# A change to a kernel

A Trainium2 kernel in Tile. Each change is traced through the code before it is run; then its result is given, and at the end why.

## The inputs

From the reference program:

~~~python
D_MODEL = 2048
BATCH = 1
SEQ = 256
DEPTH = 1
ATTN_HEADS = 8
ATTN_HEAD_DIM = 128
ATTN_WIDTH = ATTN_HEADS * ATTN_HEAD_DIM
MOBA_BLOCK = 256
MOBA_TOPK = 3
MOBA_Q_CHUNK = 32
RWKV_HEAD_DIM = 64
RWKV_WIDTH = D_MODEL - ATTN_WIDTH
RWKV_HEADS = RWKV_WIDTH // RWKV_HEAD_DIM
DECAY_LORA = 96
AAA_LORA = 96
GATE_LORA = 256
RWKV_GN_EPS = RWKV_HEAD_DIM * 1e-5
PEER_HEADS = 8
PEER_NKEYS = 128
PEER_EXPERTS = PEER_NKEYS * PEER_NKEYS
PEER_DKEY = 256
PEER_HALF = PEER_DKEY // 2
PEER_TOPK = 16
PEER_TOK_CHUNK = 128
RMS_EPS = 1e-6
NEG = -1e30
RWKV_COLS = 3 * RWKV_WIDTH + DECAY_LORA + AAA_LORA + GATE_LORA
IN_COLS = 3 * ATTN_WIDTH + RWKV_COLS
kernel_name = "hymba_moba_rwkv7_peer_block"
_drawn_inputs = setup_inputs
def setup_inputs(seed: int = 0) -> dict:
    key = jax.random.key(seed)
    ks = jax.random.split(key, 22)
    f32 = jnp.float32
    nrm = lambda kk, shape, sc: jax.random.normal(kk, shape, f32) * sc
    L = DEPTH
    return {
        'x': nrm(ks[0], (BATCH, SEQ, D_MODEL), 1.0),
        'norm1_g': 1.0 + nrm(ks[1], (L, D_MODEL), 0.02),
        'w_in': nrm(ks[2], (L, D_MODEL, IN_COLS), D_MODEL ** -0.5),
        'rwkv_mu': jax.random.uniform(ks[3], (L, RWKV_COLS), f32),
        'rwkv_w0': jnp.tile(jnp.linspace(-6.0, -1.0, RWKV_HEAD_DIM, dtype=f32), RWKV_HEADS)[None]
                   + nrm(ks[4], (L, RWKV_WIDTH), 0.1),
        'rwkv_w2': nrm(ks[5], (L, DECAY_LORA, RWKV_WIDTH), 0.1 * DECAY_LORA ** -0.5),
        'rwkv_a0': nrm(ks[6], (L, RWKV_WIDTH), 0.5),
        'rwkv_a2': nrm(ks[7], (L, AAA_LORA, RWKV_WIDTH), AAA_LORA ** -0.5),
        'rwkv_g2': nrm(ks[8], (L, GATE_LORA, RWKV_WIDTH), GATE_LORA ** -0.5),
        'rwkv_k_k': 0.85 + nrm(ks[9], (L, RWKV_WIDTH), 0.02),
        'rwkv_k_a': 1.0 + nrm(ks[10], (L, RWKV_WIDTH), 0.02),
        'rwkv_r_k': nrm(ks[11], (L, RWKV_HEADS, RWKV_HEAD_DIM), 0.1),
        'rwkv_ln_g': 1.0 + nrm(ks[12], (L, RWKV_WIDTH), 0.02),
        'rwkv_ln_b': nrm(ks[13], (L, RWKV_WIDTH), 0.02),
        'w_out': nrm(ks[14], (L, ATTN_WIDTH + RWKV_WIDTH, D_MODEL), D_MODEL ** -0.5),
        'norm2_g': 1.0 + nrm(ks[15], (L, D_MODEL), 0.02),
        'peer_wq': nrm(ks[16], (L, D_MODEL, PEER_HEADS * PEER_DKEY), D_MODEL ** -0.5),
        'peer_sub_keys': nrm(ks[17], (L, PEER_HEADS, 2, PEER_NKEYS, PEER_HALF), PEER_HALF ** -0.5),
        'peer_u': nrm(ks[18], (L, PEER_EXPERTS, D_MODEL), D_MODEL ** -0.5),
        'peer_v': nrm(ks[19], (L, PEER_EXPERTS, D_MODEL), PEER_HEADS ** -0.5),
        'final_g': 1.0 + nrm(ks[20], (D_MODEL,), 0.02),
    }
def setup_inputs(seed=0):
    import zlib
    import numpy as np
    out = dict(_drawn_inputs(seed))
    spreads = {}
    factors = {'rwkv_w2': 7.986,
     'rwkv_k_k': 43.116,
     'rwkv_k_a': 3.342,
     'rwkv_ln_g': 9.62,
     'rwkv_ln_b': 17.092,
     'final_g': 23.649,
     'norm2_g': 10.425}
    for name, (base, spread) in spreads.items():
        noise = np.random.default_rng([zlib.crc32(name.encode()), seed]).standard_normal(out[name].shape)
        drawn = base * np.exp(spread * noise) if base else spread * noise
        out[name] = __import__('jax').numpy.asarray(drawn.astype(out[name].dtype))
    for name, factor in factors.items():
        out[name] = (out[name] * factor).astype(out[name].dtype)
    return out
~~~

## The kernel

This version passes the check below. Parts that the changes do not touch are left out, as marked.

~~~python
import math
from contextlib import ExitStack
import numpy as np
import concourse.bass as bass
import concourse.tile as tile
from concourse import mybir
from concourse._compat import with_exitstack
F32 = mybir.dt.float32
F32R = mybir.dt.float32r
BF16 = mybir.dt.bfloat16
I32 = mybir.dt.int32
U32 = mybir.dt.uint32
AF = mybir.ActivationFunctionType
ALU = mybir.AluOpType
AX = mybir.AxisListType
PSUM = bass.MemoryType.PSUM
DRAM = bass.MemoryType.DRAM
P = 128
S = 256
D = 2048
KT = D // P
HK = KT // 2
AH = 8
RJ = 8
CH = 64
NC = S // CH
LOR = 96
EPS = 1e-6
GN_EPS = 64 * 1e-5
CDEC = math.exp(-0.5)
NKEY = 128
TOPK = 16
NEXP = NKEY * NKEY
BIG = -1e30
C_N1, C_N2, C_NF = 0, 16, 32
C_MR, C_MK, C_MV, C_MW, C_MA, C_MG = 48, 56, 64, 72, 73, 74
C_W0, C_A0, C_KK, C_KA, C_RK, C_LG, C_LB = 76, 84, 92, 100, 108, 116, 124
NCOL = 132
K_ID, K_BO, K_ONE = 0, 128, 256
K_MSK = 384
K_LV = K_MSK + 320
K_M1T = K_LV + 6 * 128
K_HM = K_M1T + 128
K_RS = K_HM + 128
K_AL = K_RS + NC * (CH + 1)
K_IO = K_AL + 512
K_E = K_IO + 128
K_SU = K_E + 128
NK = K_SU + 128
C0, C1, MID, DN = 28, 28, 52, 2
B1, BM = C0 * 128, (C0 + C1) * 128
BT = BM + 128 * 128
ROW = 257
# ... lines 54 to 59 left out
    same = p[:, None] // 64 == p[None] // 64
# ... lines 61 to 82 left out
def col128(a):
    return np.asarray(a).reshape(-1, P).T
def blocks(w, width):
    n = w.shape[1] // width
    return np.ascontiguousarray(w.reshape(2, HK, P, n, width).transpose(3, 0, 2, 1, 4))
def pack(x, norm1_g, w_in, rwkv_mu, rwkv_w0, rwkv_w2, rwkv_a0, rwkv_a2, rwkv_g2,
         rwkv_k_k, rwkv_k_a, rwkv_r_k, rwkv_ln_g, rwkv_ln_b, w_out, norm2_g,
         peer_wq, peer_sub_keys, peer_u, peer_v, final_g):
    A = lambda a: np.asarray(a)
# ... lines 92 to 106 left out
    return {
        "x": np.ascontiguousarray(A(x)[0].reshape(S, KT, P).transpose(2, 1, 0)),
        "cols": cols,
        "consts": consts(),
        "w_lora": blocks(w[:, o + 3072:o + 3072 + 2 * LOR], LOR),
        "w_gate": blocks(w[:, o + 3072 + 2 * LOR:], P),
        "w_rkv": blocks(np.ascontiguousarray(rw.reshape(D, 3, RJ, P).transpose(0, 2, 1, 3)).reshape(D, -1), P),
        "w_qkv": blocks(np.ascontiguousarray(w[:, :o].reshape(D, 3, AH, P).transpose(0, 2, 1, 3)).reshape(D, -1), P),
        "w2": np.ascontiguousarray(A(rwkv_w2)[0]),
        "a2": np.ascontiguousarray(A(rwkv_a2)[0]),
# ... lines 117 to 119 left out
        "w_out": np.ascontiguousarray(A(w_out)[0].reshape(KT // 2, 2, P, 4, 512).transpose(3, 0, 2, 1, 4)),
        "wq": blocks(A(peer_wq)[0], P),
        "sk": np.ascontiguousarray(A(peer_sub_keys)[0].transpose(3, 0, 1, 2).reshape(P, 16, NKEY)),
        "u": np.ascontiguousarray(u.reshape(NKEY, NKEY, 2, HK, P).transpose(1, 2, 4, 3, 0)),
        "v": np.ascontiguousarray(A(peer_v)[0].reshape(NKEY, NKEY, D)),
    }
_INS = ["x", "cols", "consts", "w_lora", "w_gate", "w_rkv", "w_qkv", "w2", "a2", "g2",
        "x_rows", "final_g", "w_out", "wq", "sk", "u", "v"]
@with_exitstack
def block_kernel(ctx: ExitStack, tc: tile.TileContext, x, cols, consts, w_lora, w_gate, w_rkv, w_qkv,
                 w2, a2, g2, x_rows, final_g, w_out, wq, sk, u, v, out, dbg=None, stage=9):
    nc = tc.nc
    dbg = dbg or {}
    T = S
    BW = 8 * S
    SYNC = mybir.DependencyInfo(mybir.DependencyClass.Sync, mybir.DependencyReason.DATA)
    cp = ctx.enter_context(tc.tile_pool(name="cp", bufs=1))
    dp = ctx.enter_context(tc.tile_pool(name="dp", bufs=1, space=DRAM))
    raws = ctx.enter_context(tc.tile_pool(name="raws", bufs=3))
    spl = ctx.enter_context(tc.tile_pool(name="spl", bufs=2))
    mp = ctx.enter_context(tc.tile_pool(name="mp", bufs=1))
    gate_d = dp.tile([P, KT, BW], F32, name="gate_d")
    rows_d = dp.tile([BT + NEXP, ROW], F32, name="rows_d")
    h_d = dp.tile([S, D], F32, name="h_d")
    def cc(base, j=0):
        return cs[:, base + j:base + j + 1]
# ... lines 146 to 148 left out
    ORDER = [("r", 0), ("r", 1)] + [x for j in range(2, RJ) for x in (("r", j), ("a", j - 2))] + [("a", AH - 2), ("a", AH - 1)]
    blocks_ = [(w_gate, m) for m in range(2)]
    for what, n in ORDER:
        blocks_ += [((w_rkv if what == "r" else w_qkv), 3 * n + i) for i in range(3)]
    halves += [(w[m, i].rearrange("p k c -> p (k c)"), HK * P) for w, m in blocks_ for i in range(2)]
    KP = (4, 5, 6, 7, 0, 1, 2, 3)
# ... lines 155 to 160 left out
    def prefetch():
# ... lines 162 to 165 left out
        raw = raws.tile([P, HK * P], F32, tag="raw", name="raw")
# ... lines 167 to 170 left out
        else:
            hi = pool.tile([P, HK * P], F32R, tag="whi", name="whi")
            lo = pool.tile([P, HK * P], F32R, tag="wlo", name="wlo")
# ... lines 174 to 176 left out
    def half():
        while len(state["ready"]) < 2 and state["next"] < len(halves):
            prefetch()
        return state["ready"].pop(0)
    def gemm_half(ps, width, xh, xl, kts, first, last):
        hi, lo = half()
        for k, kt in enumerate(kts):
            a, b = hi[:, k * width:(k + 1) * width], lo[:, k * width:(k + 1) * width]
            nc.tensor.matmul(ps, a, xh(kt), start=first and k == 0, stop=False)
            nc.tensor.matmul(ps, a, xl(kt), start=False, stop=False)
            state["mm"] = nc.tensor.matmul(ps, b, xh(kt), start=False, stop=last and k == HK - 1)
            if k % 4 == 3:
                yield
    def together(pss, width, xh, xl):
        for i in range(2):
            for ps in pss:
                yield from gemm_half(ps, width, xh, xl, range(i * HK, (i + 1) * HK), i == 0, i == 1)
    def gemm(ps, width, xh, xl):
        for i in range(2):
            yield from gemm_half(ps, width, xh, xl, range(i * HK, (i + 1) * HK), i == 0, i == 1)
    def gemm_wide(ps, xk):
        for i in range(2):
            hi, lo = half()
            for k in range(HK):
                x_ = xk(i * HK + k)
                nc.tensor.matmul(ps.rearrange("p z t -> p (z t)"), hi[:, k * P:(k + 1) * P],
                                 x_.rearrange("p z t -> p (z t)"), start=i + k == 0, stop=False, skip_group_check=True)
                state["mm"] = nc.tensor.matmul(ps[:, 0, :], lo[:, k * P:(k + 1) * P], x_[:, 0, :], start=False,
                                               stop=i == 1 and k == HK - 1, skip_group_check=True)
                if k % 4 == 3:
                    yield
    def split(hi, lo, src):
        nc.scalar.activation(hi, src, AF.Copy)
        nc.vector.tensor_tensor(lo, src, hi.bitcast(F32), op=ALU.subtract)
    def split_scaled(hi, lo, src, col):
        nc.scalar.activation(hi, src, AF.Copy, scale=col)
        nc.vector.scalar_tensor_tensor(lo, src, col, hi.bitcast(F32), op0=ALU.mult, op1=ALU.subtract)
    TW = NC * (CH + 1)
    XB = 2
    RING = {"x": 4, "e": 12, "n": 6, "r": 3, "k": 3, "v": 3, "y": 2, "b": 2}
    def tmp(name, ring="e"):
        return w1.tile([P, TW], F32, tag="t" + ring, bufs=RING[ring], name=name)
    eps_t = cp.tile([P, 1], F32, name="eps_t")
    nc.vector.memset(eps_t, EPS)
    warm1 = cp.tile([P, 1], F32, name="warm1")
    nc.scalar.activation(warm1, eps_t, AF.Sqrt)
    cs = cp.tile([P, NCOL], F32, name="cs")
    nc.sync.dma_start(cs, cols)
    xT = mp.tile([P, KT, S], F32, tag="mh", name="xT")
    ml = mp.tile([P, KT, S], F32R, tag="ml", name="ml")
# ... lines 227 to 232 left out
    kb = cp.tile([P, 384], F32, name="kb")
    ident, bones, ones = kb[:, 0:128], kb[:, 128:256], kb[:, 256:384]
    xps = ExitStack()
    xp = xps.enter_context(tc.tile_pool(name="xp", bufs=1))
    ph1 = ExitStack()
    p1 = ph1.enter_context(tc.tile_pool(name="p1", bufs=1))
    w1 = ph1.enter_context(tc.tile_pool(name="w1", bufs=1))
    pps = ExitStack()
    pp = pps.enter_context(tc.tile_pool(name="pp", bufs=1, space=PSUM))
    BANKS = {"gm": 2, "mm": 1, "pw": 1, "px": 1, "pc": 1, "ch": 2}
    def bank(tag, shape=None):
        return pp.tile(shape or [P, S], F32, tag=tag, bufs=BANKS[tag], name="ps_" + tag)
    xh = xp.tile([P, KT, S], F32R, tag="xh", name="xh")
    xl = xp.tile([P, KT, S], F32R, tag="xl", name="xl")
    xhk, xlk = (lambda kt: xh[:, kt, :]), (lambda kt: xl[:, kt, :])
    rstd1 = p1.tile([P, S], F32, name="rstd1")
    for kt in range(KT):
        split_scaled(xh[:, kt, :], xl[:, kt, :], xT[:, kt, :], cc(C_N1, kt))
    def spread(dst, sums, make):
        ps = bank("mm")
        for t in range(2):
            r_ = make([P, 2])
            nc.vector.tensor_reduce(r_[:, 0:1], sums[t], axis=AX.X, op=ALU.add)
            nc.scalar.activation(r_[:, 0:1], r_[:, 0:1], AF.Sqrt, scale=1.0 / D, bias=eps_t)
            nc.vector.reciprocal(r_[:, 1:2], r_[:, 0:1])
            dg = make([P, P])
            nc.vector.tensor_scalar(dg, ident, r_[:, 1:2], None, op0=ALU.mult)
            yield
            nc.tensor.matmul(ps[:, t * P:(t + 1) * P], ones, dg, start=(t == 0), stop=(t == 1), skip_group_check=True)
        nc.scalar.activation(dst, ps, AF.Copy)
    for kt in range(KT):
        sq = rstd1 if kt == 0 else tmp("sq1")[:, :S]
        nc.gpsimd.tensor_tensor(sq, xT[:, kt, :], xT[:, kt, :], op=ALU.mult)
        if kt:
            nc.gpsimd.tensor_tensor(rstd1, rstd1, sq, op=ALU.add)
    def first_norm():
        ps = bank("mm")
        with tc.issue_after(state["mm"].ins):
            nc.tensor.matmul(ps, ones, rstd1, start=True, stop=True)
        sd1 = tmp("sd1", "x")[:, :S]
        nc.scalar.activation(sd1, ps, AF.Sqrt, scale=1.0 / D, bias=eps_t)
        nc.vector.reciprocal(rstd1, sd1)
    mh = mp.tile([P, KT, S], F32R, tag="mh", name="mh")
    kr = p1.tile([P, NK - 384], F32, name="kr")
    def kc(base, n):
        return kr[:, base - 384:base - 384 + n]
    bo64 = p1.tile([P, P], F32, name="bo64")
    gneps = p1.tile([P, 1], F32, name="gneps")
    nc.vector.memset(gneps, GN_EPS)
    lor = p1.tile([P, 4, S], F32, name="lor")
    zt = p1.tile([P, ROW], F32, name="zt")
    nc.gpsimd.memset(zt, 0.0)
    wms = [p1.tile([P, NC, P], F32, name=f"wm{i}") for i in range(1, 6)]
    for w in wms:
        nc.gpsimd.memset(w, 0.0)
    W = lambda name, shape, bufs=1: w1.tile(shape, F32, tag=name, bufs=bufs, name=name)
    def c4(t):
        return t.rearrange("p (c t) -> p c t", c=NC)
# ... lines 291 to 296 left out
    def bd(dst, src):
        nc.gpsimd.tensor_tensor(dst.rearrange("p c (h t) -> p c h t", h=2),
                                src.unsqueeze(2).to_broadcast([P, NC, 2, CH]), hm4, op=ALU.mult)
    def mixed(ps, width, mucol, dst):
        ext = tmp("ext", "x")[:, :S + 1]
        nc.gpsimd.memset(ext[:width, 0:1], 0.0)
        nc.vector.tensor_tensor(ext[:width, 1:], ps[:width], rstd1[:width], op=ALU.mult)
        df = tmp("df", "x")[:, :S]
        nc.gpsimd.tensor_tensor(df[:width], ext[:width, :S], ext[:width, 1:], op=ALU.subtract)
        nc.vector.scalar_tensor_tensor(dst, df[:width], mucol[:width], ext[:width, 1:], op0=ALU.mult, op1=ALU.add)
    def rwkv(j, r, k, vv):
        cols_j = slice(j * P, (j + 1) * P)
        while tokens["e"] < 1:
            yield
        tokens["e"] -= 1
        l2 = W("l2", [P, 2, P], 2)
        nc.gpsimd.dma_start(l2[:LOR, 0, :], w2[:, cols_j])
        nc.gpsimd.dma_start(l2[:LOR, 1, :], a2[:, cols_j])
        ps = bank("mm")
        nc.tensor.matmul(ps, l2[:LOR, 0, :], lor[:LOR, 0, :], start=True, stop=True)
        sg = tmp("sg").rearrange("p (c t) -> p c t", c=NC)
        nc.gpsimd.memset(sg[:, :, 0:1], 0.0)
        nc.scalar.activation(sg[:, :, 1:], c4(ps), AF.Sigmoid, bias=cc(C_W0, j))
        yield
# ... lines 321 to 350 left out
        nc.vector.scalar_tensor_tensor(k2, am, 1.0, k, op0=ALU.add, op1=ALU.mult)
        while tokens["m"] < 1:
            yield
        tokens["m"] -= 1
# ... lines 355 to 386 left out
        M = W("M", [P, NC, 320], 2)
# ... lines 388 to 398 left out
        XT = W("XT", [P, NC, 128], 2)
# ... lines 400 to 411 left out
        for i in range(1, 6):
            n = 1 << i
            nblk = P // (2 * n)
            lo_ = lambda t: t.rearrange("p c (b z i) -> p c b z i", z=2, i=n)[:, :, :, 0, :]
            hi_ = lambda t: t.rearrange("p c (b z i) -> p c b z i", z=2, i=n)[:, :, :, 1, :]
            o4 = lambda t: t.rearrange("p c (b i) -> p c b i", i=n)
            wm = wms[i - 1]
            X = W("X", [P, NC, 128], XB)
            nc.vector.transpose(X.rearrange("p c s -> p (c s)"), XT.rearrange("p c s -> p (c s)"))
            pw = bank("pw", [P, NC, CH])
            for c in range(NC):
                nc.tensor.matmul(o4(pw)[:, c], M[:, c, 0:128], lo_(X)[:, c], start=(c == 0), stop=(c == NC - 1),
                                 skip_group_check=True)
            nc.vector.tensor_tensor(lo_(wm), o4(pw), lo_(lv(i).unsqueeze(1)).to_broadcast([P, NC, nblk, n]), op=ALU.mult)
            yield
            px = bank("px", [P, NC, CH])
# ... lines 428 to 433 left out
        Z = None
        for c in range(NC):
            pr = bank("ch", [P, 128])
            if Z is not None:
                nc.tensor.matmul(pr, Z, ar[:, c, :], start=True, stop=False)
            nc.tensor.matmul(pr, tm[2][:, c, :], M[:, c, 192:320], start=Z is None, stop=True)
            rb = W("rb", [P, 2, CH], 3)
# ... lines 441 to 454 left out
            if c < NC - 1:
                pz = bank("ch", [P, 128])
                nc.tensor.matmul(pz, tm[1][:, c, :], tm[2][:, c, :], start=True, stop=False)
                nc.tensor.matmul(pz, tm[0][:, c, :], sa, start=False, stop=True)
                f = fc[:, c, :]
                Zn = W("Z", [P, 128], 3)
                if Z is None:
                    nc.vector.tensor_scalar(Zn, pz, f, None, op0=ALU.mult)
                else:
                    zf = W("zf", [P, 128], 3)
                    nc.scalar.activation(zf, Z, AF.Copy, scale=f)
                    nc.vector.scalar_tensor_tensor(Zn, pz, f, zf, op0=ALU.mult, op1=ALU.add)
                Z = Zn
# ... lines 468 to 475 left out
        gg = W("gg", [P, 2, P], 2)
        nc.gpsimd.dma_start(gg, g2[:, :, cols_j])
        d2 = tmp("d2", "n")[:, :S]
        nc.scalar.activation(d2, dy, AF.Square)
# ... lines 480 to 491 left out
        ps = bank("mm")
        nc.tensor.matmul(ps, gg[:, 0, :], lor[:, 2, :], start=True, stop=False)
        nc.tensor.matmul(ps, gg[:, 1, :], lor[:, 3, :], start=False, stop=True)
        og = tmp("og", "n")[:, :S]
        nc.vector.tensor_tensor(og, o, ps, op=ALU.mult)
# ... lines 497 to 501 left out
    def attn(h, qkv):
        scale = P ** -0.5
        slope = 2.0 ** (-(h + 1.0))
        while tokens["m"] < 1:
            yield
        tokens["m"] -= 1
        R = W("M", [P, NC, 320], 2).rearrange("p a b -> p (a b)")
# ... lines 509 to 538 left out
        po = bank("mm")
        nc.tensor.matmul(po, vt[:, 0, :], pT[:, 0, :], start=True, stop=False)
        nc.tensor.matmul(po[:, P:], vt[:, 1, :], pT[:, 1, P:], start=False, stop=True)
        split(mh[:, h, :], ml[:, h, :], po)
        if "at" in dbg:
            at = tmp("at", "n")[:, :S]
            nc.scalar.activation(at, po, AF.Copy)
            nc.sync.dma_start(dbg["at"][:, h, :], at)
        tokens["m"] += 1
        yield
    live = []
# ... lines 550 to 552 left out
    def clear(n):
        for _ in range(n):
            i = len(zero)
            if i < BT // P // 8:
                zero.append(nc.sync.dma_start(gv[:, 8 * i:8 * i + 8, :], zt.unsqueeze(1).to_broadcast([P, 8, ROW])))
    def products():
        pss = [bank(b, [P, S]) for b in ("pw", "px")]
        for n, _ in enumerate(together([ps[:LOR] for ps in pss], LOR, xhk, xlk)):
# ... lines 561 to 567 left out
        for n, _ in enumerate(gemm(psg[1], P, xhk, xlk)):
# ... lines 569 to 589 left out
        def head(h):
            got = []
            for i in range(3):
                ps = bank("gm")
                yield from gemm(ps, P, xhk, xlk)
                dst = tmp("qkv"[i] + "a", "rkv"[i])[:, :S]
                nc.vector.tensor_tensor(dst, ps, rstd1, op=ALU.mult)
                got.append(dst)
            live.append(attn(h, got))
            clear(1)
        for k, (what, n) in enumerate(ORDER):
            while len(live) > 4:
                step_all()
            if what == "a":
                state["pools"] = [spl]
            yield from (pair if what == "r" else head)(n)
    def step_all(most=4):
        for g in list(live[:most]):
            if next(g, 0) == 0:
                live.remove(g)
    def deal(main):
        for _ in main:
            step_all()
    deal(products())
    def output():
        for m in range(4):
            pss = [bank("gm" if m % 2 == 0 else ("pw", "px")[t], [P, 512]) for t in range(2)]
            for n, kp in enumerate(KP):
                if m == 0 and n == 4:
                    yield "attention"
                hi, lo = half()
                for q in range(2):
                    kt = 2 * kp + q
                    for t in range(2):
                        ts_ = slice(t * P, (t + 1) * P)
                        first, last = n == 0 and q == 0, n == 7 and q == 1
                        wh, wl = hi[:, q * 512:(q + 1) * 512], lo[:, q * 512:(q + 1) * 512]
                        nc.tensor.matmul(pss[t], mh[:, kt, ts_], wh, start=first, stop=False)
                        nc.tensor.matmul(pss[t], mh[:, kt, ts_], wl, start=False, stop=False)
                        nc.tensor.matmul(pss[t], ml[:, kt, ts_], wh, start=False, stop=last)
                    yield
            yield m, pss
    while any(g.__name__ == "rwkv" for g in live):
        step_all()
    outs = output()
    for got in outs:
        if got == "attention":
            break
        step_all()
    while live:
        step_all()
    ph1.close()
# ... lines 642 to 645 left out
    ap_ = ctx.enter_context(tc.tile_pool(name="ap", bufs=16))
    spl3 = ctx.enter_context(tc.tile_pool(name="spl3", bufs=1))
    state["pools"] = [spl, spl, spl3]
    sps = ExitStack()
    sp = sps.enter_context(tc.tile_pool(name="sp", bufs=1))
    def big(name, dt=F32, shape=None):
        t = ap_.tile([P, BW], dt, tag="A", name=name)
        if shape is None:
            return t
        n = shape[0] * shape[1]
        return t[:, :n].rearrange("p (a b) -> p a b", a=shape[0])
    def chunked(name, n, width, dt=F32):
        per = BW // width
        tiles = [big(f"{name}{i}", dt, (min(per, n - i * per), width)) for i in range(-(-n // per))]
        return lambda k: tiles[k // per][:, k % per, :]
    def small(name, dt=F32):
        return sp.tile([P, S], dt, tag="s", bufs=4, name=name)
# ... lines 663 to 668 left out
    ssq = sp.tile([P, 2, 4], F32, name="ssq")
    def turned(m):
        for kk in range(4 * m, 4 * m + 4):
            ps = bank("mm")
            for t in range(2):
                nc.tensor.transpose(ps[:, t * P:(t + 1) * P], ht[t][:, kk * P:(kk + 1) * P], ident)
            nc.scalar.activation(hg(kk), ps, AF.Copy, scale=cc(C_N2, kk))
            split(yhk(kk), ylk(kk), hg(kk))
            yield
    for got in outs:
# ... lines 679 to 683 left out
        for t in range(2):
            nc.vector.tensor_tensor(ht[t][:, cs_], ht[t][:, cs_], pss[t], op=ALU.add)
            nc.scalar.activation(jk[:, t * 512:(t + 1) * 512], ht[t][:, cs_], AF.Square, accum_out=ssq[:, t, m:m + 1])
            nc.gpsimd.dma_start(h_d[t * P:(t + 1) * P, cs_], ht[t][:, cs_])
        live.append(turned(m))
    while live:
        step_all()
    if "h" in dbg:
# ... lines 692 to 697 left out
    rstd2 = sp.tile([P, S], F32, name="rstd2")
    live.append(spread(rstd2, [ssq[:, t, :] for t in range(2)], lambda sh: small("sp2")[:, :sh[1]]))
    iota = sp.tile([P, P], F32, name="iota")
    nc.sync.dma_start(iota, consts[:, K_IO:K_IO + P])
    nx = [mp.tile([P, HK, 2, S], F32R, tag=tag, name="nx") for tag in ("mh", "ml")]
    nk = lambda kt: nx[kt // HK][:, kt % HK]
    sck = [chunked(f"sc{t}", 16, NKEY) for t in range(2)]
    def scores(b, ps):
        skb = sp.tile([P, NKEY], F32, tag="skb", bufs=2, name="skb")
        nc.gpsimd.dma_start(skb, sk[:, b, :])
        qt = small("qt")
        nc.vector.tensor_tensor(qt, ps, rstd2, op=ALU.mult)
# ... lines 710 to 721 left out
    def top16(vals, idx, src, scratch):
        nc.vector.max(out=vals[:, 0:8], in_=src)
        nc.vector.max_index(out=idx[:, 0:8], in_max=vals[:, 0:8], in_values=src)
        nc.vector.match_replace(out=scratch, in_to_replace=vals[:, 0:8], in_values=src, imm_value=-3.0e38)
        nc.vector.max(out=vals[:, 8:16], in_=scratch)
        nc.vector.max_index(out=idx[:, 8:16], in_max=vals[:, 8:16], in_values=scratch)
    chosen = {}
    b4 = [P, 4, 16, 16]
    tks = [big(f"topk{t}") for t in range(2)]
    sv_of = lambda t: tks[t][:, 0:256].rearrange("p (a k) -> p a k", a=16)
    si_of = lambda t: tks[t][:, 256:512].bitcast(U32).rearrange("p (a k) -> p a k", a=16)
    def firsts():
        for b in range(16):
            for t in (1, 0):
                while scored["n"] <= b:
                    yield 0
                scr = small("scr")
                top16(sv_of(t)[:, b, :], si_of(t)[:, b, :], sck[t](b), scr[:, :NKEY])
                yield 1.6
    scored, finding = {"n": 0}, firsts()
    def queries():
        for b in range(16):
            ps = bank("gm")
            yield from gemm(ps, P, yhk, ylk)
            live.append(scores(b, ps))
    credit = 0.0
    for _ in queries():
        step_all()
        credit = min(credit + 0.3, 2.0)
        if credit > 0:
            credit -= next(finding, 0)
    while live:
        step_all()
    def choose(t):
        tk, sv, si = tks[t], sv_of(t), si_of(t)
        sif = tk[:, 512:768].rearrange("p (a k) -> p a k", a=16)
        m = lambda i: tk[:, 768 + i * P:768 + (i + 1) * P].rearrange("p (h k) -> p h k", h=8)
        best, bi, e, kx, kf = m(0), m(1).bitcast(U32), m(2), m(3).bitcast(U32), m(4)
        pk = big("pick")
        pick, tr = (pk[:, 384 * i:384 * i + 384].rearrange("p (a b) -> p a b", a=3) for i in range(2))
        m3 = lambda i: pick[:, i, :].rearrange("p (h k) -> p h k", h=8)
        nc.vector.tensor_copy(sif, si)
        sv4 = sv.rearrange("p (h z) k -> p h z k", z=2)
        sif4 = sif.rearrange("p (h z) k -> p h z k", z=2)
        oh = big("oh")[:, 0:1024].rearrange("p (h s k) -> p h s k", h=4, s=16)
        for h in range(0, 8, 4):
            nc.vector.tensor_tensor(oh, sv4[:, h:h + 4, 0, :].unsqueeze(3).to_broadcast(b4),
                                    sv4[:, h:h + 4, 1, :].unsqueeze(2).to_broadcast(b4), op=ALU.add)
            yield 1.2
            for q in range(4):
                scr = small("scr")
                top16(best[:, h + q, :], bi[:, h + q, :], oh[:, q].rearrange("p a b -> p (a b)"), scr)
                yield 2.2
        nc.vector.tensor_tensor(e, best, best[:, :, 0:1].to_broadcast([P, 8, 16]), op=ALU.subtract)
        nc.scalar.activation(e, e, AF.Exp)
        sm = sp.tile([P, 8, 1], F32, tag="sm", bufs=2, name="sm")
        yield 0.3
        nc.vector.tensor_reduce(sm, e, axis=AX.X, op=ALU.add)
        nc.vector.reciprocal(sm, sm)
        nc.vector.tensor_tensor(m3(2), e, sm.to_broadcast([P, 8, 16]), op=ALU.mult)
        yield 0.7
        for z in (1, 0):
            if z == 0:
                nc.vector.tensor_scalar(kx, bi, 4, None, op0=ALU.logical_shift_right)
            else:
                nc.vector.tensor_scalar(kx, bi, 15, None, op0=ALU.bitwise_and)
            nc.vector.tensor_copy(kf, kx)
            for h in range(0, 8, 4):
                hs = slice(h, h + 4)
                nc.vector.tensor_tensor(oh, kf[:, hs].unsqueeze(3).to_broadcast(b4),
                                        iota[:, 0:16].unsqueeze(1).unsqueeze(1).to_broadcast(b4), op=ALU.is_equal)
                yield 1.2
                nc.vector.tensor_tensor(oh, oh, sif4[:, hs, z, :].unsqueeze(2).to_broadcast(b4), op=ALU.mult)
                yield 1.2
                nc.vector.tensor_reduce(m3(z)[:, hs], oh, axis=AX.X, op=ALU.add)
                yield 1.2
        pt = bank("mm", [P, 3, P])
        for i in range(3):
            nc.tensor.transpose(pt[:, i, :], pick[:, i, :], ident)
        yield 0.3
        nc.scalar.activation(tr, pt, AF.Copy)
        chosen[t] = tr
        yield 0.1
    NB = 4
    act = [sp.tile([P, P], F32, name=f"act{t}") for t in range(2)]
    def table(t):
        while t not in chosen:
            yield 0
        tr = chosen[t]
        b3 = [P, NB, P]
        col = lambda i, n: tr[:, i, n:n + NB].unsqueeze(2).to_broadcast(b3)
        row = iota.unsqueeze(1).to_broadcast(b3)
        made = {}
        def marks(n):
            ob = big("ob")
            o1, o2, og = (ob[:, i * NB * P:(i + 1) * NB * P].rearrange("p (n k) -> p n k", n=NB) for i in range(3))
            nc.vector.tensor_tensor(o2, row, col(1, n), op=ALU.is_equal)
            yield 0.78
            nc.vector.tensor_tensor(o1, row, col(0, n), op=ALU.is_equal)
            made[n] = o1, o2, og
            yield 0.78
        def weighted(n, i):
            _, o2, og = made[n]
            nc.scalar.activation(og[:, i, :], o2[:, i, :], AF.Copy, scale=tr[:, 2, n + i:n + i + 1])
        def sums(q, gc):
            nc.sync.dma_start(gate_d[:, t * 8 + q, :], gc.rearrange("p a t b -> p (a t b)"))
            w = big("mt")[:, 0:1024].rearrange("p (a t b) -> p a t b", t=8, b=8)
            nc.gpsimd.tensor_tensor(w, gc[:, :, 0:8], gc[:, :, 8:16], op=ALU.add)
            for k in (4, 2):
                nc.gpsimd.tensor_tensor(w[:, :, 0:k], w[:, :, 0:k], w[:, :, k:2 * k], op=ALU.add)
            a_ = act[t].rearrange("p (a b) -> p a b", b=8)
            if q:
                nc.gpsimd.tensor_tensor(w[:, :, 0], w[:, :, 0], w[:, :, 1], op=ALU.add)
                nc.gpsimd.tensor_tensor(a_, a_, w[:, :, 0], op=ALU.add)
            else:
                nc.gpsimd.tensor_tensor(a_, w[:, :, 0], w[:, :, 1], op=ALU.add)
        gcs, late = {}, []
        def product(n):
            o1, _, og = made.pop(n)
            ps = bank(("pw", "px")[n // NB % 2], [P, NB, P])
            for i in range(NB):
                nc.tensor.matmul(ps[:, i, :], o1[:, i, :], og[:, i, :], start=True, stop=True, skip_group_check=True)
                if i % 2:
                    yield 0.02
            late.append((ps, n))
        def taken():
            ps, n = late.pop(0)
            q, k = n // 16, n % 16
            if q not in gcs:
                gcs[q] = big(f"gc{q % 2}").rearrange("p (a t b) -> p a t b", t=16, b=8)
            nc.scalar.activation(gcs[q][:, :, k:k + NB].rearrange("p a t b -> p t a b"),
                                 ps.rearrange("p t (a b) -> p t a b", b=8), AF.Copy)
            if k == 16 - NB:
                sums(q, gcs.pop(q))
        for n in range(0, P + 2 * NB, NB):
            if n < P:
                yield from marks(n)
            if NB <= n <= P:
                for i in range(NB):
                    weighted(n - NB, i)
                yield 0.02
            if late:
                taken()
                yield 0.02
            if 2 * NB <= n:
                yield from product(n - 2 * NB)
        while late:
            taken()
            yield 0.02
        chosen[t, "table"] = True
    place = cp.tile([P, P], I32, name="place")
    eint = sp.tile([P, P], I32, name="eint")
    nblk = cp.tile([P, 1], I32, name="nblk")
    def places():
        while not ((0, "table") in chosen and (1, "table") in chosen):
            yield 0
        V = nc.vector
        wk, we = big("wk"), big("we")
        nc.sync.dma_start(we[:, 0:256], consts[:, K_E:K_E + 256])
        enum, upper = we[:, 0:128], we[:, 128:256]
        f = lambda i: wk[:, i * P:(i + 1) * P]
        m = [f(0), f(1)]
        alone, sums, rank, inside = [f(2), f(3)], [f(4), f(5), f(6)], [f(7), f(8), f(9)], [f(10), f(11)]
        both, mid, pos, tmp_ = f(12), f(13), f(14), f(15)
        tot = sp.tile([P, 4], F32, name="tot")
        off = sp.tile([P, 4], F32, name="off")
        for t in range(2):
            V.tensor_scalar(m[t], act[t], 0.0, None, op0=ALU.is_gt)
            V.memset(m[t][:, NKEY - DN:], 0.0)
        V.tensor_tensor(both, m[0], m[1], op=ALU.mult)
        yield 0.8
        for t in range(2):
            V.tensor_tensor(alone[t], m[t], both, op=ALU.subtract)
            V.tensor_tensor_scan(sums[t], ones, alone[t], 0.0, op0=ALU.mult, op1=ALU.add)
            V.tensor_copy(tot[:, t:t + 1], sums[t][:, P - 1:P])
            yield 0.9
        def ranks(cols):
            a, n = cols
            ps = bank("pc", [P, 2, 4])
            nc.tensor.matmul(ps[:, 0, 0:n], upper, tot[:, a:a + n], start=True, stop=True, skip_group_check=True)
            nc.tensor.matmul(ps[:, 1, 0:n], ones, tot[:, a:a + n], start=True, stop=True, skip_group_check=True)
            return ps
        ps = ranks((0, 2))
        yield 0.3
        V.tensor_copy(off[:, 0:2], ps[:, 0, 0:2])
        V.tensor_tensor(mid, m[0], m[1], op=ALU.max)
        V.scalar_tensor_tensor(pos, mid, -1.0, enum, op0=ALU.mult, op1=ALU.mult)
        V.scalar_tensor_tensor(tmp_, mid, -float(BT), pos, op0=ALU.mult, op1=ALU.add)
        V.scalar_tensor_tensor(pos, enum, float(BT), tmp_, op0=ALU.add, op1=ALU.add)
        yield 1.2
        for t, n, base in ((0, C0, 0), (1, C1, B1)):
            V.scalar_tensor_tensor(rank[t], sums[t], off[:, t:t + 1], alone[t], op0=ALU.add, op1=ALU.subtract)
            V.scalar_tensor_tensor(inside[t], rank[t], float(n * P), alone[t], op0=ALU.is_lt, op1=ALU.mult)
            V.tensor_tensor(mid, mid, inside[t], op=ALU.subtract)
            V.scalar_tensor_tensor(tmp_, rank[t], float(base), inside[t], op0=ALU.add, op1=ALU.mult)
            V.tensor_tensor(pos, pos, tmp_, op=ALU.add)
            yield 2.6
        V.tensor_tensor_scan(sums[2], ones, mid, 0.0, op0=ALU.mult, op1=ALU.add)
        V.tensor_copy(tot[:, 2:3], sums[2][:, P - 1:P])
        ps = ranks((2, 1))
        yield 0.5
        V.tensor_copy(off[:, 2:4], ps[:, :, 0])
        V.scalar_tensor_tensor(rank[2], sums[2], off[:, 2:3], mid, op0=ALU.add, op1=ALU.subtract)
        V.scalar_tensor_tensor(tmp_, rank[2], float(BM), mid, op0=ALU.add, op1=ALU.mult)
        V.tensor_tensor(pos, pos, tmp_, op=ALU.add)
        V.tensor_copy(place, pos)
        V.tensor_scalar(off[:, 3:4], off[:, 3:4], 127.0, None, op0=ALU.add)
        V.tensor_copy(nblk, off[:, 3:4])
        V.tensor_scalar(nblk, nblk, 7, None, op0=ALU.logical_shift_right)
        V.tensor_copy(eint, enum)
        chosen["places"] = True
        yield 2
    As, gts, done = [], {}, []
    hid = {"n": 0}
    def gates_of(g):
        if g not in gts and g < NKEY // 8:
            gts[g] = big(f"gt{g % 2}").rearrange("p (q t) -> p q t", q=KT)
            nc.gpsimd.dma_start(gts[g], gate_d[:, :, g * P:(g + 1) * P])
        return gts.get(g)
    rows = {}
    def gated(i2, eng=nc.gpsimd):
        if i2 % 7 == 0:
            rows[0] = big("at")
            n = min(7, NKEY - i2)
            eng.tensor_copy(rows[0][:, 0:n * ROW].rearrange("p (n c) -> p n c", c=ROW)[:, :, T].bitcast(I32),
                                  eint[:, i2:i2 + n])
        g = gates_of(i2 // 8)
        if i2 % 8 == 1:
            gates_of(i2 // 8 + 1)
            gts.pop(i2 // 8 - 1, None)
        at = rows[0][:, i2 % 7 * ROW:(i2 % 7 + 1) * ROW]
        k = i2 % 8
        eng.tensor_tensor(at[:, 0:T].rearrange("p (q t) -> p q t", q=KT),
                          As[i2 // 8][:, k, :].rearrange("p (q t) -> p q t", q=KT),
                          g.rearrange("p q (t b) -> p q t b", b=8)[:, :, :, k], op=ALU.mult)
        return at
    def scatter():
        while "places" not in chosen:
            yield 0
        gates_of(0)
        yield 0
        for i2 in range(NKEY - DN):
            while hid["n"] <= i2:
                yield 0
            at = gated(i2)
            s_ = nc.gpsimd.indirect_dma_start(
                out=rows_d, out_offset=bass.IndirectOffsetOnAxis(ap=place[:, i2:i2 + 1], axis=0),
                in_=at, in_offset=None)
            for z_ in done:
                tc.declare_no_dep(s_.ins, z_.ins, reason="other rows")
            for z_ in zero:
                tc.add_manual_dep(s_.ins, z_.ins.name, SYNC, reason="zeros first")
            done.append(s_)
            yield 2.6
    summed = []
    def gelu():
        part, dst, i2 = summed.pop()
        state["gelu"] = nc.scalar.activation(dst, part, AF.Gelu)
        hid["n"] = i2 + 1
    def hidden():
        for i2 in range(NKEY):
            if i2 % 8 == 0:
                As.append(big(f"A{i2 // 8}").rearrange("p (e t) -> p e t", e=8))
            ps = bank("gm", [P, 2, S])
            wide = gemm_wide(ps, nk)
            next(wide)
            if summed:
                gelu()
            yield
            yield from wide
            part = small("part")
            nc.scalar.activation(part, ps[:, 1, :], AF.Copy)
            nc.vector.tensor_tensor(part, part, ps[:, 0, :], op=ALU.add)
            summed.append((part, As[-1][:, i2 % 8, :], i2))
        gelu()
    def both_choices():
        yield from finding
        for t in (1, 0):
            yield from choose(t)
    def tables():
        for t in (1, 0):
            yield from table(t)
        yield from places()
    STEP = 1.44
    beside = [[both_choices(), 0.55, 0.0], [tables(), 0.38, 0.0], [scatter(), 1.0, 0.0]]
    def run(b, most=None):
        while b[2] > 0 and (most is None or most > 0):
            c = next(b[0], None)
            if c is None:
                b[1], b[2] = 0, 0
                return
            b[2] -= c
            if c == 0:
                b[2] = min(b[2], 0)
                return
    for n, _ in enumerate(hidden()):
        for b in beside:
            b[2] = min(b[2] + STEP * b[1], 2 * STEP)
            run(b)
    for b in beside:
        for _ in b[0]:
            pass
    vf = v.rearrange("a b d -> (a b) d")
    acc = [None] * 8
    for b, tag in zip((0, 1, 4, 5, 2, 3, 6, 7), ("mm", "pw", "px", "pc", "ch", "ch", "gm", "gm")):
        acc[b] = bank(tag, [P, 512])
    u_end = state["dve"]
    sps.close()
    vp = ctx.enter_context(tc.tile_pool(name="vp", bufs=1))
    def halves_of(at):
        ah = vp.tile([P, T], F32R, tag="ah", bufs=3, name="ah")
        al_ = vp.tile([P, T], F32R, tag="al_", bufs=3, name="al_")
        split(ah, al_, at)
        return ah, al_
    def products_of(t, q, ah, al_, vh, vl, first, end):
        ps, ts_ = acc[t * 4 + q], slice(t * P, (t + 1) * P)
        nc.tensor.matmul(ps, ah[:, ts_], vh, start=first, stop=False, skip_group_check=True)
        nc.tensor.matmul(ps, ah[:, ts_], vl, start=False, stop=False, skip_group_check=True)
        nc.tensor.matmul(ps, al_[:, ts_], vh, start=False, stop=end, skip_group_check=True)
    def rows_at(row, k=0):
        if k % 7 == 0:
            rows[1] = big("ag")
        ag = rows[1][:, k % 7 * ROW:(k % 7 + 1) * ROW]
        rd = nc.sync.dma_start(ag, rows_d[row:row + P, :] if isinstance(row, int) else rows_d[bass.ds(row, P), :])
        return ag, rd
    def gather(ag):
        raw = big("vraw")
        nc.gpsimd.indirect_dma_start(out=raw, out_offset=None, in_=vf,
                                     in_offset=bass.IndirectOffsetOnAxis(ap=ag[:, T:ROW].bitcast(I32), axis=0))
        return raw
    def divided(ag, raw):
        ah, al_ = halves_of(ag[:, 0:T])
        hi, lo = big("vhi", F32R), big("vlo", F32R)
        split(hi, lo, raw)
        return ah, al_, hi, lo
    def block(tiles, ah, al_, hi, lo, end):
        for t in tiles:
            for q in range(4):
                sl = slice(q * 512, (q + 1) * 512)
                products_of(t, q, ah, al_, hi[:, sl], lo[:, sl], False, end)
    for i2 in range(NKEY - DN, NKEY):
        with tc.issue_after(state["gelu"].ins), tc.issue_after(u_end.ins):
            ah, al_ = halves_of(gated(i2, nc.vector)[:, 0:T])
        for i in range(2):
            hi, lo = half()
            for t in range(2):
                for q in range(2):
                    sl = slice(q * 512, (q + 1) * 512)
                    products_of(t, i * 2 + q, ah, al_, hi[:, sl], lo[:, sl], i2 == NKEY - DN, False)
    order = []
    for i in range(max(C0, C1, -(-MID // 2))):
        for n, row, tiles in ((2 * i, BM, (0, 1)), (i, 0, (0,)), (2 * i + 1, BM, (0, 1))):
            if n < {BM: MID, 0: C0}[row]:
                order.append((row + n * P, tiles))
        if i >= 4:
            order.append((B1 + (i - 4) * P, (1,))) if i - 4 < C1 else None
    order += [(B1 + n * P, (1,)) for n in range(max(0, max(C0, C1, -(-MID // 2)) - 4), C1)]
    assert len(order) == len(set(order)) == C0 + C1 + MID
    ends = {t: max(k for k, (_, ts) in enumerate(order) if t in ts) for t in range(2)}
    read, raws_, cut = [], [], []
    for k in range(len(order) + 5):
        if k < len(order):
            ag, rd = rows_at(order[k][0], k)
            if k < 6:
                for s_ in done:
                    tc.add_manual_dep(rd.ins, s_.ins.name, SYNC, reason="rows")
            read.append(ag)
        if 1 <= k <= len(order):
            raws_.append(gather(read[k - 1]))
        if 3 <= k < len(order) + 3:
            cut.append(divided(read[k - 3], raws_[k - 3]))
        if k == 12:
            warm = vp.tile([P, 1], F32, name="warm")
            nc.scalar.activation(warm, eps_t, AF.Sqrt)
        if k >= 5:
            j = k - 5
            for t in order[j][1]:
                block((t,), *cut[j], ends[t] == j)
    count = nc.values_load(nblk[0:1, 0:1], min_val=0, max_val=128,
                           skip_runtime_bounds_check_because="a count of at most 16384 experts in blocks of 128")
    with tc.For_i(MID, count, 1) as i:
        ag, _ = rows_at(i * P + BM)
        block((0, 1), *divided(ag, gather(ag)), True)
    gf = mp.tile([P, D], F32, tag="ml", name="gf")
    nc.gpsimd.dma_start(gf, final_g.rearrange("(o d) -> o d", o=1).to_broadcast([P, D]))
    yr = mp.tile([P, 2, D], F32, tag="mh", name="yr")
    nc.sync.dma_start(yr, h_d.rearrange("(t p) d -> p t d", p=P))
    ss3 = vp.tile([P, 2, 4], F32, name="ss3")
    zs = [big(f"z{t}") for t in range(2)]
    def last(t):
        r3 = vp.tile([P, 2], F32, tag="r3", bufs=2, name="r3")
        nc.vector.tensor_reduce(r3[:, 0:1], ss3[:, t, :], axis=AX.X, op=ALU.add)
        nc.scalar.activation(r3[:, 0:1], r3[:, 0:1], AF.Sqrt, scale=1.0 / D, bias=eps_t)
        nc.vector.reciprocal(r3[:, 1:2], r3[:, 0:1])
        for m in (0, 2, 1, 3):
            sl = slice(m * 512, (m + 1) * 512)
            if m < 2:
                nc.scalar.activation(yr[:, t, sl], zs[t][:, sl], AF.Copy, scale=r3[:, 1:2])
            else:
                nc.vector.tensor_scalar(yr[:, t, sl], zs[t][:, sl], r3[:, 1:2], None, op0=ALU.mult)
            nc.sync.dma_start(out[t * P:(t + 1) * P, sl], yr[:, t, sl])
    def times_g(t, m, eng):
        sl = slice(m * 512, (m + 1) * 512)
        eng.tensor_tensor(zs[t][:, sl], yr[:, t, sl], gf[:, sl], op=ALU.mult)
    for t in range(2):
        for m in range(4):
            yc = yr[:, t, m * 512:(m + 1) * 512]
            nc.vector.tensor_tensor(yc, yc, acc[t * 4 + m], op=ALU.add)
            sq = big("sq3")[:, :512]
            nc.scalar.activation(sq, yc, AF.Square, accum_out=ss3[:, t, m:m + 1])
            if m < 3:
                times_g(t, m, nc.vector if m == 1 else nc.gpsimd)
        times_g(t, 3, nc.vector)
        last(t)
    pps.close()
def kernel(**inputs):
    import concourse.bacc as _bacc
    import concourse.tile as _tile
    from concourse.bass_utils import run_bass_kernel_spmd as _run
    packed = pack(**inputs)
    nc = _bacc.Bacc("TRN2", target_bir_lowering=False, num_devices=1)
    arrays, args = {}, []
    for name in _INS:
        a = packed[name]
        arrays[f"in_{name}_dram"] = a
        args.append(nc.dram_tensor(f"in_{name}_dram", a.shape, mybir.dt.from_np(a.dtype), kind="ExternalInput").ap())
    out = nc.dram_tensor("out_0_dram", (S, D), F32, kind="ExternalOutput").ap()
    with _tile.TileContext(nc) as tc:
        block_kernel(tc, *args, out)
    r = _run(nc, [arrays], core_ids=[0])
    o = np.asarray(r.results[0]["out_0_dram"])
    return o.reshape(1, S, D)
~~~

## The check

Each version is built for the chip and then run in the instruction-level simulator with its race detector on. The run must end, and the outputs must be finite and agree with the reference within bounds. A version can fail by a data race, a semaphore race, a deadlock, NaN or inf, wrong values, a read of memory that it has not written, or a refusal by the build. The simulator fills memory that was never written with NaN and refuses most reads of bytes that still belong to an earlier tile. Tile gives a tile its slot at its first write; tiles of one tag take their slots in the order in which the code first writes them, while other ready work may be reordered; a deadlock over slots is found when the kernel is built.

## Change 1, to the kernel above

~~~diff
--- before.py
+++ after.py
@@ -805,7 +805,7 @@
     NB = 4
     act = [sp.tile([P, P], F32, name=f"act{t}") for t in range(2)]
     def table(t):
-        while t not in chosen:
+        while 0 not in chosen or 1 not in chosen:
             yield 0
         tr = chosen[t]
         b3 = [P, NB, P]
@@ -943,7 +943,7 @@
         if i2 % 7 == 0:
             rows[0] = big("at")
             n = min(7, NKEY - i2)
-            eng.tensor_copy(rows[0][:, 0:n * ROW].rearrange("p (n c) -> p n c", c=ROW)[:, :, T].bitcast(I32),
+            nc.gpsimd.tensor_copy(rows[0][:, 0:n * ROW].rearrange("p (n c) -> p n c", c=ROW)[:, :, T].bitcast(I32),
                                   eint[:, i2:i2 + n])
         g = gates_of(i2 // 8)
         if i2 % 8 == 1:
@@ -963,7 +963,7 @@
         for i2 in range(NKEY - DN):
             while hid["n"] <= i2:
                 yield 0
-            at = gated(i2)
+            at = gated(i2, nc.gpsimd if i2 % 2 else nc.vector)
             s_ = nc.gpsimd.indirect_dma_start(
                 out=rows_d, out_offset=bass.IndirectOffsetOnAxis(ap=place[:, i2:i2 + 1], axis=0),
                 in_=at, in_offset=None)
@@ -972,7 +972,7 @@
             for z_ in zero:
                 tc.add_manual_dep(s_.ins, z_.ins.name, SYNC, reason="zeros first")
             done.append(s_)
-            yield 2.6
+            yield 2.3
     summed = []
     def gelu():
         part, dst, i2 = summed.pop()
@@ -1003,7 +1003,7 @@
             yield from table(t)
         yield from places()
     STEP = 1.44
-    beside = [[both_choices(), 0.55, 0.0], [tables(), 0.38, 0.0], [scatter(), 1.0, 0.0]]
+    beside = [[both_choices(), 0.6, 0.0], [tables(), 0.45, 0.0], [scatter(), 1.0, 0.0]]
     def run(b, most=None):
         while b[2] > 0 and (most is None or most > 0):
             c = next(b[0], None)
@@ -1097,11 +1097,14 @@
             j = k - 5
             for t in order[j][1]:
                 block((t,), *cut[j], ends[t] == j)
-    count = nc.values_load(nblk[0:1, 0:1], min_val=0, max_val=128,
-                           skip_runtime_bounds_check_because="a count of at most 16384 experts in blocks of 128")
-    with tc.For_i(MID, count, 1) as i:
-        ag, _ = rows_at(i * P + BM)
-        block((0, 1), *divided(ag, gather(ag)), True)
+        if k == 40:
+            count = nc.values_load(nblk[0:1, 0:1], min_val=0, max_val=128,
+                                   skip_runtime_bounds_check_because="a count of at most 16384 experts in blocks of 128")
+            with tc.For_i(MID, count, 1) as i:
+                rows[2] = rows[1]
+                ag, _ = rows_at(i * P + BM)
+                rows[1] = rows[2]
+                block((0, 1), *divided(ag, gather(ag)), False)
     gf = mp.tile([P, D], F32, tag="ml", name="gf")
     nc.gpsimd.dma_start(gf, final_g.rearrange("(o d) -> o d", o=1).to_broadcast([P, D]))
     yr = mp.tile([P, 2, D], F32, tag="mh", name="yr")
~~~

### Trace

1. The diff, hunk by hunk.
- `table(t)` now waits for both `chosen[0]` and `chosen[1]`. It touches trace order and the slots of tag "A".
- In `gated`, the index copy into column `T` is always on `nc.gpsimd`. It reads `eint` and writes the `at` tile.
- In `scatter`, the product alternates: even `i2` on `nc.vector`, odd on `nc.gpsimd`.
- The scatter's charge goes from 2.6 to 2.3.
- The `beside` rates go from 0.55 and 0.38 to 0.6 and 0.45.
- The `For_i` over the surplus blocks moves from after the unrolled loop to `k == 40`. It saves and restores `rows[1]`, and `end` becomes False. It touches tag "A", `ah`, `al_` and all eight `acc` banks.

2. Can the new wait in `table` spin for ever? `tables()` yields 0 until both choices exist, and `run` returns on `c == 0`. `both_choices` does not depend on `tables`. The closing drain, `for b in beside: for _ in b[0]: pass`, empties `both_choices` first. Both keys exist before `tables` is drained, so no endless generator remains.

3. Does the delay let the `A0..A15` tiles fill all 16 slots of "A"? `hidden` yields four times per `i2`, 512 steps in all.
- The credits `firsts` earns during the queries are 64 × 0.3 = 19.2 of 51.2, so about 32 remains.
- One `choose` costs 20 + 1.0 + 14.4 + 0.4, about 35.8.
- Old: `choose(1)` ends near (32 + 35.8) / 0.792 = step 86, and the tables start there. Two tables and `places` cost about 52.5 × 2 + 11.8 = 117. At 0.547 a step they end near step 300, `i2` = 75.
- New: both choices end near 103.6 / 0.864 = step 120. 117 / 0.648 = 181 more steps end near step 301, again `i2` = 75.

So about ten `A` tiles exist when the scatter starts, as before.

4. Are the other holders of "A" small enough? At the start of the tables (step 120) there are four `A` tiles and two `pick`. Near step 210 there are seven `A`, one `pick`, about three `ob`, one or two `gc` and one `mt`, about 14. Near step 282 there are nine `A`, one `pick`, three `ob`, two `gc` and one `mt`, about 16. This last count needs care. An `ob` is freed by `product`'s matmuls, which need a `pw` or `px` bank. `gc` and `mt` are freed by the DMA and the sums, which need no further "A" tile. A cycle would therefore need roughly three more `A` tiles. The scatter then retires 5.76 / 2.3 = 2.5 experts per `i2`, faster than one is added.

5. Is the product legal on VectorE? `at[:, 0:T]`, the `As` slice and the gate view are fp32 in SBUF, shaped [128, 16, 16], all starting at partition 0. The Trainium skill lists VectorE as the engine for elementwise work. Its hang rule for two SBUF inputs needs different start quadrants, and here both inputs start in quadrant 0.

6. Is each scattered row complete? For `i2` = 0, GpSimd writes columns `T` of rows 0 to 6 and VectorE writes columns 0 to 255 of row 0. The DMA reads `in_=at`, all 257 columns, so it depends on both writers, and Tile emits both waits. For `i2` = 1 the product is on GpSimd. For `i2` = 125 (125 % 7 = 6) the copy made at 119 with n = 7 supplied its index. Later rows of the tile are disjoint bytes, so a DMA in flight is not disturbed.

7. Can the vector queue block itself? A product for `i2` is traced only when `hid["n"] > i2`, so its `gelu`, and the vector add that feeds that `gelu`, are traced earlier. No wait points forward.

8. The last two experts call `gated(i2, nc.vector)` after `sps.close()`. 126 % 7 = 0, so the copy, with n = 2, reads `eint`, a tile of the closed pool `sp`. Formerly it ran on VectorE ahead of the product. Now it is on GpSimd, and nothing through the product orders it before the write of `ah`. Does `vp` cover `eint`?
- `vp` holds `ah` 3 × 1024, `al_` 3 × 1024 and `warm`, `ss3`, `r3`: about 6.3 KiB.
- In `sp`, printed tiles first made ahead of `eint` are `ssq`, `rstd2` 1024, `iota` 512, "s" 4096, `skb` 1024 and two `act` 1024, about 7.5 KiB. If slots are laid out in that order, `eint` lies beyond everything `vp` writes.

Tile's releases also depend on all accessors of a tile. Columns `T` of this last `at` are not consumed: `halves_of` takes `[:, 0:T]`. The hazard closes on the sizes, with the layout order an assumption.

9. The moved loop: is `k == 40` reached, and do its names exist? 28 + 28 + 52 = 108 orders give k = 0 to 112. `rows[1]` was made at k = 35. In the loop `rows_at(i * P + BM)` has k = 0, so it makes a fresh "ag". The restored `rows[1]` is the k = 35 tile, into which k = 41 (41 % 7 = 6) writes its last row. Without the restore k = 41 would write the loop's tile; the line `rows[1] = rows[2]` prevents that. `ag` is rebound at k = 41 before it is appended.

10. Slots at the loop. At k = 40, `cut[37]` was made and `block` consumed `cut[35]`.
- `ah`/`al_`: `cut[36]` and `cut[37]` hold two of three, and the loop takes the third. At k = 41 `divided` makes `cut[38]` in the slot that the loop left.
- "A": one `ag`, raws 38 and 39, four `hi`/`lo` tiles, that is seven. The loop adds `ag`, `raw`, `hi`, `lo`: eleven of 16.

Every tile crossing the loop has been written before it. No slot is awaited from an instruction after the loop.

11. Accumulation. `products_of` starts each bank only at `i2 == NKEY - DN`, before the loop; `block` always passes first = False. The loop adds to open banks with `end` False. `ends[t]` is beyond j = 35, since blocks for both tiles run on past i = 20, so the stop flag is still given once, later. The sum only changes order. The skill's `has_written` rule then accumulates throughout, as no `first_mm` intervenes.

12. Ordering of the loop's reads and register. `nblk` is in `cp`, written in `places`, long before. The `rows_d` reads at k < 6 carry waits on every scatter in `done` and precede the loop on the sync queue. A read issued at k = 40 or inside the loop comes after those waits. DMAs in flight at loop entry (gathers 38 and 39, the row read 40) have consumers after the loop; Tile generates those waits, its back edge drains, and no printed line bypasses it.

13. Weighing. No step yields a certain fault. The riskiest access is the GpSimd read of `eint` after `sps.close()`, closed by the extent of `vp`; next comes the loop amid live tiles, closed by the slot counts and `rows[1] = rows[2]`. The forecast is that the version passes, with residual doubt about work in flight across the loop boundary.

Verdict before the run: it passes the check (chance of passing: 76 in 100).

### Result

The version passed the check. It also gave the right result on a Trainium2 chip.

## Why change 1 passed

A near version deadlocked:

~~~text
DeadlockException: Deadlock detected!
Tile ah_17647 (needed by I-17629, BassTileLoopBlock from kernel.py::1099) is waiting for a slot of tag 'ah' (without tag= or offset=, a tile's tag is its name) of pool 'vp' (bufs=3); all of that tag's slots are held by ah_17552, ah_17577, ah_17614.
If the tiles on a line above must be live at the same time, raise bufs= for their tag or give some of them another tag.
  line 1152, in kernel: with _tile.TileContext(nc) as tc:
~~~

From that version to this one:

~~~diff
--- before.py
+++ after.py
@@ -1094,4 +1094,8 @@
             warm = vp.tile([P, 1], F32, name="warm")
             nc.scalar.activation(warm, eps_t, AF.Sqrt)
+        if k >= 5:
+            j = k - 5
+            for t in order[j][1]:
+                block((t,), *cut[j], ends[t] == j)
         if k == 40:
             count = nc.values_load(nblk[0:1, 0:1], min_val=0, max_val=128,
@@ -1102,8 +1106,4 @@
                 rows[1] = rows[2]
                 block((0, 1), *divided(ag, gather(ag)), False)
-        if k >= 5:
-            j = k - 5
-            for t in order[j][1]:
-                block((t,), *cut[j], ends[t] == j)
     gf = mp.tile([P, D], F32, tag="ml", name="gf")
     nc.gpsimd.dma_start(gf, final_g.rearrange("(o d) -> o d", o=1).to_broadcast([P, D]))
~~~

The place that could most easily have broken is the surplus loop, now traced in the middle of the unrolled blocks at `k == 40`. Tag `ah` has `bufs=3`, and `divided` inside the loop needs one `ah` and one `al_`.

At k = 40 `cut.append(divided(read[k - 3], raws_[k - 3]))` has just made `cut[37]`. In the passing order the lines `if k >= 5:` … `block((t,), *cut[j], ends[t] == j)` then trace the last matmuls that read `cut[35]`. Only `cut[36]` and `cut[37]` still hold a slot, so the loop takes the third and gives it back before `cut[38]` at k = 41.

The near version traced the loop first and those same lines after it. Its message says that `ah_17647`, needed by the `BassTileLoopBlock`, waits while `ah_17552`, `ah_17577` and `ah_17614` hold every slot. These are likely `cut[35]`, `cut[36]` and `cut[37]`. The reader that would free the oldest stood after the loop and depends on it, since both write the same `acc` banks, and the loop is scheduled as one unit, so Tile found the deadlock while building.

The rule, from the message and the code: when all of a tag's slots are held at the loop, the slot that it takes must be freed by work that can run before it, here by matmuls traced before it, or `bufs=` must be raised or another tag given. `rows[1] = rows[2]` keeps the row read of k = 41 in the k = 35 tile, and first = False in `block` keeps the accumulation right, as steps 9 and 11 traced.

The trace in hindsight. Step 10 decided it: `block` had consumed `cut[35]`, so `cut[36]` and `cut[37]` hold two of three `ah` slots.

Step 4 is false where `gc` is freed by sums "which need no further "A" tile": `sums` itself takes `w = big("mt")`, tag "A". Its margin of "roughly three more `A` tiles" was a guess. Step 8's "about 6.3 KiB" is false: 6144 bytes for `ah` and `al_` plus 4, 32 and 16 make 6196 bytes, 6.05 KiB before any padding. That step also rested on an assumed layout order.

The result settles that no deadlock over "A" arises, that the `eint` read is accepted, and that no race was found in work in flight across the loop. Whether the loop body ran at all for these inputs is not shown. Which layout or release protects `eint` is not shown.

To carry over. When a Tile loop is moved into the middle of an unrolled pipeline, count for each tag it allocates the tiles whose last reader is traced after the loop and depends on it; they must leave free as many slots as the loop takes for its own tiles of that tag, so here the order of the consuming block and the loop decided.
